# A change to a kernel

A Trainium2 kernel in raw Bass. Each change is traced through the code before it is run; then its result is given, and at the end why.

## The inputs

From the reference program:

~~~python
D_MODEL = 1024
BATCH = 1
SEQ = 512
DEPTH = 1
DEC_BATCH = 1
DEC_SEQ = 32
PAST_LEN = 256
CHUNK = 64
Q_BLOCK = 128
HG_HEADS = 4
HG_KDIM = 128
HG_VDIM = 128
HG_WIDTH = HG_HEADS * HG_KDIM
FOX_HEADS = 8
FOX_HEAD_DIM = 64
FOX_WIDTH = FOX_HEADS * FOX_HEAD_DIM
MIX_WIDTH = HG_WIDTH + FOX_WIDTH
IN_SPLITS = [HG_WIDTH, 2 * HG_WIDTH, 3 * HG_WIDTH, 4 * HG_WIDTH,
             4 * HG_WIDTH + FOX_WIDTH, 4 * HG_WIDTH + 2 * FOX_WIDTH, 4 * HG_WIDTH + 3 * FOX_WIDTH]
IN_COLS = 4 * HG_WIDTH + 3 * FOX_WIDTH + FOX_HEADS
N_EXPERTS = 16
N_GROUPS = 4
EXPERTS_PER_GROUP = N_EXPERTS // N_GROUPS
TOP_K = 2
D_EXPERT = 512
N_MOD = 6
FOX_F_BIAS_INIT = 3.0
EPS = 1e-6
kernel_name = 'hybrid_hgrn2_fox_moe_stream_step'
_drawn_inputs = setup_inputs
def setup_inputs(seed: int = 0) -> dict:
    key = jax.random.key(seed)
    ks = jax.random.split(key, 24)
    f32 = jnp.float32
    def nrm(k, shape, scale=1.0):
        return jax.random.normal(k, shape, f32) * scale
    d_in = D_MODEL ** -0.5
    return {
        'x_prompt': nrm(ks[0], (BATCH, SEQ, D_MODEL)),
        'x_sample': nrm(ks[1], (DEC_BATCH, DEC_SEQ, D_MODEL)),
        'cache_fox_k': nrm(ks[2], (DEPTH, DEC_BATCH, PAST_LEN, FOX_HEADS, FOX_HEAD_DIM)),
        'cache_fox_v': nrm(ks[3], (DEPTH, DEC_BATCH, PAST_LEN, FOX_HEADS, FOX_HEAD_DIM)),
        'cache_fox_logf': jax.nn.log_sigmoid(FOX_F_BIAS_INIT + nrm(ks[4], (DEPTH, DEC_BATCH, PAST_LEN, FOX_HEADS))),
        'state_hgrn': nrm(ks[5], (DEPTH, DEC_BATCH, HG_HEADS, HG_KDIM, HG_VDIM), 0.5),
        'c_prompt': nrm(ks[6], (BATCH, D_MODEL)),
        'c_sample': nrm(ks[7], (DEC_BATCH, D_MODEL)),
        'norm_mix_gain': 1.0 + nrm(ks[8], (DEPTH, D_MODEL), 0.02),
        'norm_ffn_gain': 1.0 + nrm(ks[9], (DEPTH, D_MODEL), 0.02),
        'w_ada': nrm(ks[10], (DEPTH, D_MODEL, N_MOD * D_MODEL), 0.5 * d_in),
        'b_ada': nrm(ks[11], (DEPTH, N_MOD * D_MODEL), 0.02),
        'w_in': nrm(ks[12], (DEPTH, D_MODEL, IN_COLS), d_in),
        'hg_lower_bounds': nrm(ks[13], (DEPTH, HG_WIDTH), 0.1),
        'hg_norm_gain': 1.0 + nrm(ks[14], (DEPTH, HG_WIDTH), 0.02),
        'fox_f_bias': FOX_F_BIAS_INIT + nrm(ks[15], (DEPTH, FOX_HEADS), 0.1),
        'fox_out_gain': 1.0 + nrm(ks[16], (DEPTH, FOX_WIDTH), 0.02),
        'w_out': nrm(ks[17], (DEPTH, MIX_WIDTH, D_MODEL), MIX_WIDTH ** -0.5),
        'w_router': nrm(ks[18], (D_MODEL, N_EXPERTS), d_in),
        'b_router': nrm(ks[19], (N_EXPERTS,), 0.01),
        'w_exp_gate': nrm(ks[20], (DEPTH, N_EXPERTS, D_MODEL, D_EXPERT), d_in),
        'w_exp_up': nrm(ks[21], (DEPTH, N_EXPERTS, D_MODEL, D_EXPERT), d_in),
        'w_exp_down': nrm(ks[22], (DEPTH, N_EXPERTS, D_EXPERT, D_MODEL), D_EXPERT ** -0.5),
        'final_norm_gain': 1.0 + nrm(ks[23], (D_MODEL,), 0.02),
    }
def setup_inputs(seed=0):
    import zlib
    import numpy as np
    out = dict(_drawn_inputs(seed))
    spreads = {}
    factors = {'state_hgrn': 8.0,
     'hg_norm_gain': 28.959,
     'fox_out_gain': 16.862,
     'final_norm_gain': 8.467,
     'norm_ffn_gain': 4.035}
    for name, (base, spread) in spreads.items():
        noise = np.random.default_rng([zlib.crc32(name.encode()), seed]).standard_normal(out[name].shape)
        drawn = base * np.exp(spread * noise) if base else spread * noise
        out[name] = jnp.asarray(drawn.astype(out[name].dtype))
    for name, factor in factors.items():
        out[name] = (out[name] * factor).astype(out[name].dtype)
    return out
~~~

## The kernel

This version passes the check below. Parts that the changes do not touch are left out, as marked.

~~~python
from contextlib import ExitStack
import concourse.bass as bass
from concourse import mybir
F32 = mybir.dt.float32
I32 = mybir.dt.int32
ALU = mybir.AluOpType
ACT = mybir.ActivationFunctionType
AX = mybir.AxisListType
P = 128
D = 1024
KT = D // P
SEQ, NDEC, PAST = 512, 32, 256
TOK = SEQ + NDEC
HALF = TOK // 2
NTILE = 5
ROWS = [P] * 4 + [NDEC]
HGH, HW = 4, 512
FH, FD = 8, 64
NE, NG, EPG = 16, 4, 4
# ... lines 20 to 26 left out
SLOT = 2048
# ... lines 28 to 35 left out
def build(nc, a, out):
    ctx = ExitStack()
    with ctx:
        def sb(name, shape, dt=F32):
            return ctx.enter_context(nc.sbuf_tensor(name, shape, dt))
        def sem(name):
            return ctx.enter_context(nc.semaphore(name))
        W = sb("weights", [P, 12 * SLOT])
        x = sb("x", [P, NTILE, D])
        hT = sb("hT", [P, KT, TOK])
        R = sb("R", [P, 18560])
        ident = sb("ident", [P, P])
        cpad = sb("cpad", [P, KT, 32])
        st = sb("stats", [P, 160])
        bank = [ctx.enter_context(nc.psum_tensor(f"bank{i}", [P, 512], F32)) for i in range(8)]
        def view(t, off, *shape):
            n = 1
            for s in shape:
                n *= s
            v = t[:, off:off + n]
            if len(shape) == 2:
                v = v.rearrange("p (a b) -> p a b", b=shape[1])
            if len(shape) == 3:
                v = v.rearrange("p (a b c) -> p a b c", b=shape[1], c=shape[2])
            return v
        hflat = hT[:, :, :].rearrange("p k t -> p (k t)")
        WA = 8 * SLOT
# ... lines 63 to 82 left out
        S = view(W, WA + 6656, HGH, P)
        hgain = view(W, WA + 7168, HW)
        lmask = view(W, WA + 7680, 6, 32)
        ip, it, ix = (view(W, WA + 6144 + 32 * n, 32).bitcast(I32) for n in range(3))
        mgt, mxf, mtmp = (view(W, WA + 6240 + 32 * n, 32) for n in range(3))
        h1 = [view(W, WA, D), view(W, WA + D, D)]
        fr = view(W, WA, TOK)
        ex = view(W, WA + 544, TOK)
        lg = view(W, WA + 1088, TOK)
        fkt = [view(W, WA + 1632, HW), view(W, WA + 2144, HW)]
        cf = view(W, WA + 3584, 800)
        msb = view(W, WA + 4608, HW)
        badd = view(W, WA + 5120, HW)
        ssel = view(W, WA + 2656, 800)
        lfo = view(W, WA + 3456, NTILE, FH)
        lpast = view(W, WA + 3496, 2, FH)
        fbias = view(W, WA + 3512, 1)
# ... lines 100 to 102 left out
        ckB = view(W, WA, FH, SEQ)
        ckS = view(W, 4 * SLOT, FH, PAST + NDEC)
        fgain = view(W, 4 * SLOT + 2304, HW)
        kc = view(hflat, 0, 2, HW)
        vc = view(hflat, D, 2, HW)
        kcT = view(hflat, 2 * D, 4, PAST)
# ... lines 109 to 112 left out
        oT = view(W, WA + 6144, 4, P)
        wff = view(W, WA + 7872, KT, FH)
        mod1 = view(R, 0, 2, 2 * D)
        mod2 = view(W, WA + 4096, 2, D)
# ... lines 117 to 124 stand in the diff
        ck_d = dram("ck_d", (FH, SEQ))
        cks_d = dram("cks_d", (FH, PAST + NDEC))
        h2_d = dram("h2_d", (TOK, D))
        y_d = dram("y_d", (2 * TOK, D))
        plan, where = [], {}
        def grp(name, b, eng):
            where[name] = len(plan)
            plan.append((name, b, eng))
        grp("cT", 0, "act")
        for i in range(NTILE):
            grp(f"hT{i}0", 2 + 2 * (i % 2), "act")
            grp(f"hT{i}1", 3 + 2 * (i % 2), "act")
# ... lines 137 to 159 left out
        for step, after in reversed(list(zip(range(-1, NTILE), (1, 4, 6, 8, 10, 11)))):
# ... lines 161 to 181 left out
        steps_of = [(n_q, q, c) for n_q, q in enumerate(QT) for c in range(4)]
# ... lines 183 to 192 left out
        for kind, n_q, q, c in fox:
# ... lines 194 to 202 left out
            if kind == "v" and c == 3:
                grp(f"fo{q}", 6, "dve")
            if kind == "o":
# ... lines 206 to 223 stand in the diff
        read_out = {"act": sem("act_read_out"), "dve": sem("dve_read_out")}
        rank, before, last = {}, {}, {}
        count = {"act": 0, "dve": 0}
# ... lines 227 to 231 left out
        def filled(eng, name):
            eng.wait_ge(pe_done, where[name] + 1)
        def taken(eng, name):
            who, n = rank[name]
            eng.wait_ge(read_out[who], n)
        order = {"act": [], "dve": []}
        def read(eng, name, ins):
            assert rank[name] == (eng, len(order[eng]) + 1), name
            order[eng].append(name)
            ins.then_inc(read_out[eng], 1)
# ... lines 242 to 244 left out
        s_x = [sem(f"x_in{i}") for i in range(NTILE)]
# ... lines 246 to 280 left out
        s_pexp = sem("fox_exp_ready")
        s_fq = sem("fox_squares_summed")
        s_fo = sem("fox_out_ready")
# ... lines 284 to 292 stand in the diff
        s_lx = sem("logits_centered")
        s_lex = sem("logits_exp")
        s_mk = sem("expert_mask_ready")
# ... lines 296 to 301 left out
        def vlink(dve, ins):
            steps["dve"] += 1
            ins.then_inc(s_dv, 1)
            dve.wait_ge(s_dv, steps["dve"])
# ... lines 306 to 345 left out
        def wslot(name, width):
            s, _, n, _ = loads[name]
            return view(W, s * SLOT, n * SLOT // width, width)
# ... lines 349 to 370 left out
        prb = view(R, T0, NTILE, NE)
# ... lines 372 to 428 left out
        def load_piece(sp, par, place, e, piece, two_before):
# ... lines 430 to 433 left out
            ks = dst.shape[1] // 2
            ks = slice((piece % 2) * ks, (piece % 2 + 1) * ks)
            sp.dma_start(dst[:, ks, :], src[:, ks, :]).then_inc(s_we[par][place % 2], 16)
        def load_x(sp):
            for i in range(4):
                sp.dma_start(x[:, i, :], a["x_prompt"][0, i * P:(i + 1) * P, :]).then_inc(s_x[i], 16)
            sp.dma_start(x[0:NDEC, 4, :], a["x_sample"][0]).then_inc(s_x[4], 16)
        @block.sync
        def _(sp):
# ... lines 443 to 447 left out
            for name, _, _ in ring:
# ... lines 449 to 456 left out
                if name.startswith("ada"):
                    r, k = int(name[3]), int(name[5])
                    sp.dma_start(wslot(name, SLOT)[:, 0, :], w_ada[:, k, r * SLOT:(r + 1) * SLOT]).then_inc(s_w[s], 16)
                elif name.startswith("wo"):
                    k = int(name[2])
                    sp.dma_start(wslot(name, D), w_out[:, 2 * k:2 * k + 2, :]).then_inc(s_w[s], 16)
                else:
                    sp.dma_start(wslot(name, HW), w_in[:, :, cols[name]:cols[name] + HW]).then_inc(s_w[s], 16)
            recent = [None, None]
            def first_pieces(e, places, pieces):
                for place, piece in zip(places, pieces):
                    load_piece(sp, e, place, e, piece, recent.pop(0))
                    recent.append((s_we[e][place % 2], 16 * (place // 2 + 1)))
            sp.wait_ge(s_fo, NTILE)
# ... lines 471 to 483 stand in the diff
            for gi in range(2):
                n = P if gi == 0 else NDEC
                sp.dma_start(gateF[0:n, gi, :], bcast(mod_d[gi, 5 * D:6 * D], n)).then_inc(s_ph3, 16)
# ... lines 487 to 502 left out
            with sp.Fori(1, NE // 3) as three:
                for par in range(3):
                    next_expert(par, three * 3 + par, three)
            next_expert(0, NE - 1, NE // 3)
            pairs = sp.value_load(base_i[0:1, NE + 1:NE + 2], min_val=NE, max_val=MAXT // 2)
# ... lines 508 to 510 left out
            def load_y(i):
                n = ROWS[i]
                sp.dma_start(ya[i][0:n, :], y_d[i * P:i * P + n, :]).then_inc(s_ya[i], 16)
                sp.dma_start(yb[i][0:n, :], y_d[TOK + i * P:TOK + i * P + n, :]).then_inc(s_ya[i], 16)
# ... lines 515 to 527 left out
        def _(pool):
# ... lines 529 to 539 left out
            def bias_rows(r):
                for gi in range(2):
                    pool.dma_start(badd[gi:gi + 97:32, :], bada[r]).then_inc(s_badd, 16)
            def mod_rows(r):
                taken(pool, f"ada{r}")
                for gi in range(2):
                    pool.dma_start(mod_d[gi, r * SLOT:(r + 1) * SLOT].rearrange("(j n) -> j n", j=4),
                                   msb[gi:gi + 97:32, :]).then_inc(s_modw, 16)
# ... lines 548 to 589 left out
            pool.dma_start(out["fox_logf_sample"][0, 0], lfo[0:NDEC, 4, :]).then_inc(s_lout, 16)
            pool.dma_start(ck_d, cf[0:8, 0:SEQ]).then_inc(s_ckw, 16)
            pool.dma_start(cks_d, cf[0:8, SEQ:SEQ + PAST + NDEC]).then_inc(s_ckw, 16)
# ... lines 593 to 607 left out
            pool.dma_start(ckS[0:NDEC].rearrange("p h t -> p (h t)"),
                           bcast(cks_d.rearrange("h t -> (h t)"), NDEC)).then_inc(s_ckr, 16)
# ... lines 610 to 612 left out
            def mask_future(q):
                blk = ckB[:, :, q * P:(q + 1) * P] if q < 4 else ckS[0:NDEC, :, PAST:]
# ... lines 615 to 627 left out
            taken(pool, "ho4")
            for gi in range(2):
                n = P if gi == 0 else NDEC
# ... lines 631 to 636 stand in the diff
            taken(pool, "ob4")
            pool.dma_start(wrt, a["w_router"].rearrange("(k p) e -> p k e", p=P)).then_inc(s_brt, 16)
            pool.dma_start(brt, bcast(a["b_router"], P)).then_inc(s_brt, 16)
# ... lines 640 to 648 left out
            for c in range(2):
                g.iota(entry[:, c * NTILE:(c + 1) * NTILE, 0], [[P, NTILE]], base=0, channel_multiplier=1,
                       allow_small_or_imprecise_dtypes=True)
# ... lines 652 to 677 stand in the diff
            last_quarter, last_y = pool.to_reg(4 * TOK - 1), pool.to_reg(8 * TOK - 1)
            h2_quarters = h2_d.rearrange("t (g d) -> (t g) d", g=4)
            y_quarters = y_d.rearrange("t (g d) -> (t g) d", g=4)
# ... lines 681 to 733 left out
        def _(act):
            A = nc.scalar
# ... lines 736 to 741 left out
            for i in range(NTILE):
                n = ROWS[i]
                act.wait_ge(s_x[i], 16)
                if i:
                    act.wait_ge(s_ss, i)
                A.activation(h1[0][0:n, :], x[0:n, i, :], ACT.Square, accum_out=st[0:n, i:i + 1]).then_inc(s_ss, 1)
# ... lines 748 to 774 left out
            for h in range(HGH):
# ... lines 776 to 778 left out
                A.activation(ex, ex, ACT.Ln, bias=1.0).then_inc(s_ln, 1)
                act.wait_ge(s_kx, h + 1)
                A.activation(kk[:, h, :], fr, ACT.Exp).then_inc(s_kk, 1)
# ... lines 782 to 795 left out
            def exp_levels(i):
                n = ROWS[i]
                for lv in levels(n):
                    seen["lv"] += 1
                    act.wait_ge(s_lv, seen["lv"])
                    A.activation(X[i % 2][:, lv, :, 0:n], X[i % 2][:, lv, :, 0:n], ACT.Exp).then_inc(s_le, 1)
            def exp_ends(i):
                n = ROWS[i]
                act.wait_ge(s_ke, i + 1)
                A.activation(E[i % 2][:, :, 0:n], bb[:, :, i * P:i * P + n], ACT.Exp).then_inc(s_le, 1)
                A.activation(kE[i % 2][:, :, 0:n], kE[i % 2][:, :, 0:n], ACT.Exp).then_inc(s_le, 1)
# ... lines 807 to 809 left out
            A.activation(ssel[0:8, 0:TOK], ssel[0:8, 0:TOK], ACT.Ln, bias=1.0).then_inc(s_ln, 1)
# ... lines 811 to 813 left out
            for item in schedule:
# ... lines 815 to 819 left out
                if item[0] == "hgrn":
                    i = item[1]
                    if i >= 0:
# ... lines 823 to 830 left out
                        for h in range(HGH):
                            A.activation(squares[0:n, h, :], bank[4][0:n, h * P:(h + 1) * P],
                                         ACT.Square, accum_out=st[0:n, 10 + 4 * i + h:11 + 4 * i + h]).then_inc(s_sq, 1)
                    if i + 2 < NTILE:
                        exp_ends(i + 2)
            def fox_squares(n_q):
# ... lines 837 to 841 left out
                A.activation(osq[0:n, :], foxo[0:n, q, :], ACT.Square, accum_out=st[0:n, 80 + n_q:81 + n_q]).then_inc(s_fq, 1)
            for kind, n_q, q, c in fox:
                n = ROWS[q]
                nb = q + 1 if q < 4 else 3
                L = (q + 1) * P if q < 4 else PAST + NDEC
                buf = 2 * (c % 2)
                if kind == "s":
                    if n_q == 3 and c == 0:
                        for j in range(2):
                            filled(act, f"kcT{j}")
                            read("act", f"kcT{j}", A.copy(kcT[:, :, j * P:(j + 1) * P], bank[7][:, :].rearrange("p (a b) -> p a b", a=4)))
                    for h in (2 * c, 2 * c + 1):
                        taken(act, f"s{q}{h}")
                        sums = 60 + 8 * (n_q % 2) + h
                        A.activation(pp[buf + h % 2][0:n, 0:L], pp[buf + h % 2][0:n, 0:L], ACT.Exp, bias=st[0:n, 50 + h:51 + h], scale=-1.0,
                                     accum_out=st[0:n, sums:sums + 1]).then_inc(s_pexp, 1)
                if kind == "t":
                    filled(act, f"t{q}{2 * c}")
                    src = bank[4][:, :].rearrange("p (a b) -> p a b", a=4)
                    if q < 4:
                        ins = A.copy(pT[buf][:, 0:nb, :], src[:, 0:nb, :])
                    else:
                        alink(act, A.copy(pT[buf][:, 0:2, 0:NDEC], src[:, 0:2, 0:NDEC]))
                        ins = A.copy(pT[buf][0:NDEC, 2, 0:NDEC], src[0:NDEC, 2, 0:NDEC])
# ... lines 866 to 869 left out
            for i in range(NTILE):
                n = ROWS[i]
                filled(act, f"m{i}0")
                if i == 0:
# ... lines 874 to 897 stand in the diff
            act.sem_inc(s_ye, 1)
            total = act.value_load(base_i[0:1, NE:NE + 1], min_val=2 * NE, max_val=MAXT)
            later_pairs = act.value_load(base_i[0:1, NE + 2:NE + 3], min_val=NE - 1, max_val=MAXT // 2 - 1)
            def silu(t):
                act.wait_ge(s_gu, t + 1)
                A.activation(hs, bank[2][:, 0:P], ACT.Silu).then_inc(s_sil, 1)
            def y_out(n, place):
                act.wait_ge(s_yd, n + 1)
                A.copy(ysb[:, bass.ds(place * QD, QD)], bank[6][:, 0:QD]).then_inc(s_ye, 1)
# ... lines 907 to 922 left out
            def gate_a(i):
                n = ROWS[i]
                act.wait_ge(s_ya[i], 32)
                A.activation(ya[i][0:n, :], ya[i][0:n, :], ACT.Copy, scale=gA[0:n, i:i + 1]).then_inc(s_ga, 1)
# ... lines 927 to 929 left out
            for i in range(NTILE):
                n = ROWS[i]
                if i + 3 < NTILE:
                    gate_a(i + 3)
                act.wait_ge(s_comb, i + 1)
# ... lines 935 to 947 stand in the diff
            vlink(dve, V.tensor_reduce(s5[1], prb, AX.X, ALU.add))
            vlink(dve, V.reciprocal(s5[1], s5[1]))
            vlink(dve, V.tensor_tensor(prb, prb, wide(s5[1]), ALU.mult))
            dve.wait_ge(s_brt, 32)
            vlink(dve, V.tensor_tensor(sel, prb, brt.unsqueeze(1).broadcast_to([P, NTILE, NE]), ALU.add))
            def ranks(values, rk):
                n = values.shape[1]
                greater, equal = (c[:, 0:n] for c in cmps)
                other, own = (values.unsqueeze(d).broadcast_to([P, n, EPG, EPG]) for d in (2, 3))
                V.tensor_tensor(greater, other, own, ALU.is_gt)
                vlink(dve, V.tensor_tensor(equal, other, own, ALU.is_equal))
                vlink(dve, V.tensor_tensor(equal, equal, before4.unsqueeze(1).broadcast_to([P, n, EPG, EPG]), ALU.mult))
# ... lines 960 to 967 left out
            vlink(dve, V.tensor_reduce(g20[1].rearrange("p n g -> p (n g)"), t80[1].rearrange(fours, j=EPG), AX.X, ALU.add))
            ranks(g20[1], g20[2])
            vlink(dve, V.tensor_scalar(g20[3], g20[2], 0.0, None, ALU.is_equal))
# ... lines 971 to 976 stand in the diff
            vlink(dve, V.tensor_scalar(cnt_i, cnt_i, -ET, None, ALU.bitwise_and))
            vlink(dve, V.tensor_scalar(tf[1], cnt_i, 1.0 / ET, 2.0, ALU.mult, ALU.max))
# ... lines 979 to 981 left out
            pb = bank[3][:, 0:NTILE * NE].rearrange("p (n e) -> p n e", e=NE)
            read("dve", "pos", V.tensor_tensor(t80[2], pb, tf[3].unsqueeze(1).broadcast_to([P, NTILE, NE]), ALU.add))
# ... lines 984 to 995 left out
            V.tensor_scalar(quarter_out, quarter, float(32 * TOK), None, ALU.add)
            V.tensor_tensor(row_hot, iota_r.unsqueeze(1).broadcast_to([P, 2 * NTILE, P]),
                            dst_r.unsqueeze(2).broadcast_to([P, 2 * NTILE, P]), ALU.is_equal)
            vlink(dve, V.tensor_tensor(tile_hot, iota_t.unsqueeze(1).broadcast_to([P, 2 * NTILE, MAXT + 2]),
                                       dst_t.unsqueeze(2).broadcast_to([P, 2 * NTILE, MAXT + 2]), ALU.is_equal))
            V.tensor_tensor(tile_entry, tile_hot.unsqueeze(3).broadcast_to([P, 2 * NTILE, MAXT + 2, 2]),
                            entry.unsqueeze(2).broadcast_to([P, 2 * NTILE, MAXT + 2, 2]), ALU.mult).then_inc(s_oh, 1)
            V.tensor_copy(ntile_i[0:1, :], tf[1][0:1, :])
            V.memset(base_i[0:1, 0:1], 0)
            vlink(dve, V.tensor_copy(base_i[0:1, 1:NE + 1], tf[2][0:1, :]))
            vlink(dve, V.tensor_scalar(base_i[0:1, NE + 1:NE + 2], tf[2][0:1, NE - 1:NE], 1.0, None, ALU.add))
            vlink(dve, V.tensor_scalar(base_i[0:1, NE + 1:NE + 2], base_i[0:1, NE + 1:NE + 2], 1, None, ALU.arith_shift_right))
            vlink(dve, V.tensor_scalar(base_i[0:1, NE + 2:NE + 3], base_i[0:1, NE + 1:NE + 2], -1.0, None, ALU.add))
# ... lines 1009 to 1026 left out
        def _(dve):
            V = nc.vector
            def rstd(y, ss, width):
                n, w = y.shape[0], y.shape[1]
                v, t = st[0:n, 110:110 + w], st[0:n, 118:118 + w]
                vlink(dve, V.tensor_scalar(v, ss, 1.0 / width, EPS, ALU.mult, ALU.add))
                yi = y.bitcast(I32)
                vlink(dve, V.tensor_scalar(yi, v.bitcast(I32), 1, None, ALU.logical_shift_right))
                vlink(dve, V.tensor_scalar(yi, yi, -1.0, float(0x5f3759df), ALU.mult, ALU.add))
                for _ in range(3):
                    if w == 1:
                        vlink(dve, V.scalar_tensor_tensor(t, y, v, y, ALU.mult, ALU.mult))
                    else:
                        vlink(dve, V.tensor_tensor(t, y, y, ALU.mult))
                        vlink(dve, V.tensor_tensor(t, t, v, ALU.mult))
                    vlink(dve, V.tensor_scalar(t, t, -0.5, 1.5, ALU.mult, ALU.add))
                    vlink(dve, V.tensor_tensor(y, y, t, ALU.mult))
# ... lines 1044 to 1055 left out
            for i in range(NTILE):
# ... lines 1057 to 1059 left out
                V.tensor_scalar(h1[i % 2][0:n, :], x[0:n, i, :], st[0:n, 5 + i:6 + i], None, ALU.mult).then_inc(s_h1, 1)
# ... lines 1061 to 1070 left out
            for gi in range(2):
                sc = modT[:, gi, KT:]
# ... lines 1073 to 1082 left out
            for h in range(HGH):
# ... lines 1084 to 1091 left out
                V.tensor_tensor(fr, lg, fr, ALU.subtract).then_inc(s_kx, 1)
# ... lines 1093 to 1118 left out
            def end_exponents(i):
                n = ROWS[i]
                bt = bb[:, :, i * P:i * P + n]
                V.tensor_tensor(kE[i % 2][:, :, 0:n], bt[:, :, n - 1:n].broadcast_to([P, HGH, n]), bt, ALU.subtract).then_inc(s_ke, 1)
# ... lines 1123 to 1147 left out
            V.scalar_tensor_tensor(lf[0:8, SEQ + PAST:], cf[0:8, SEQ:TOK], 0.0, ssel[0:8, SEQ:TOK], ALU.min, ALU.subtract).then_inc(s_lf, 1)
# ... lines 1149 to 1234 left out
            for kind, n_q, q, c in fox:
# ... lines 1236 to 1239 left out
                if kind == "s":
# ... lines 1241 to 1243 left out
                    for h in (2 * c, 2 * c + 1):
# ... lines 1245 to 1248 left out
                        read("dve", f"s{q}{h}", V.tensor_tensor_reduce(pp[buf + h % 2][0:n, 0:L], bank[buf + h % 2][0:n, 0:L], cb[0:n, h, 0:L],
                                                                       -float(FD) ** -0.5, 3e38, ALU.add, ALU.min, st[0:n, 50 + h:51 + h]))
                if kind == "t":
# ... lines 1252 to 1255 left out
                    else:
                        vlink(dve, V.tensor_copy(pT[buf + 1][:, 0:2, 0:NDEC], src[:, 0:2, 0:NDEC]))
                        ins = V.tensor_copy(pT[buf + 1][0:NDEC, 2, 0:NDEC], src[0:NDEC, 2, 0:NDEC])
# ... lines 1259 to 1265 left out
            rstd(st[:, 85:90], st[:, 80:85], HW)
            for i in range(NTILE):
                n, c = ROWS[i], 85 + QT.index(i)
                V.scalar_tensor_tensor(foxo[0:n, i, :], foxo[0:n, i, :], st[0:n, c:c + 1], fgain[0:n, :], ALU.mult, ALU.mult).then_inc(s_fo, 1)
            for i in range(NTILE):
                n = ROWS[i]
                filled(dve, f"m{i}1")
                read("dve", f"m{i}1", V.tensor_copy(hT[:, 4:8, i * P:i * P + n],
                                                    bank[(1, 3)[i % 2]][:, :].rearrange("p (k t) -> p k t", k=4)[:, :, 0:n]))
            dve.wait_ge(s_mod1, 80)
            for gi in range(2):
# ... lines 1277 to 1300 stand in the diff
            read("dve", "y40", ins)
            dve.wait_ge(s_x[4], 32)
            taken(dve, "y40")
# ... lines 1304 to 1314 stand in the diff
            def reorder_rows(t, place):
                dve.wait_ge(s_gath[0], t // 2 * 16 + 16)
                if not isinstance(t, int) or t:
# ... lines 1318 to 1338 left out
            def combine(i):
                n, gi = ROWS[i], i // 4
# ... lines 1341 to 1343 left out
                V.tensor_tensor(A_, A_, gateF[0:n, gi, :], ALU.mult).then_inc(s_gated, 1)
            def roots(first, stop):
                dve.wait_ge(s_fsq, stop)
                rstd(st[:, 105 + first:105 + stop], st[:, 100 + first:100 + stop], D)
# ... lines 1348 to 1376 left out
        def _(pe):
            T = nc.tensor
            issued = []
            def begin(name):
                if before[name]:
                    taken(pe, before[name])
            def end(name, ins):
                assert where[name] == len(issued), (name, len(issued), plan[len(issued)])
                issued.append(name)
                ins.then_inc(pe_done, 1)
# ... lines 1387 to 1402 left out
            def turned(name, b, src, n, blocks):
                begin(name)
                for j in range(blocks):
                    ins = T.transpose(chunk(bank[b])[:, j, 0:n], src[0:n, j * P:(j + 1) * P], ident[0:n, 0:n])
                end(name, ins)
# ... lines 1408 to 1545 left out
            for kind, n_q, q, c in fox:
# ... lines 1547 to 1551 left out
                if kind == "s":
# ... lines 1553 to 1560 left out
                    for h in pair:
                        begin(f"s{q}{h}")
                    for h in pair:
                        hr = slice(FD * (h % 2), FD * (h % 2) + FD)
                        lhs, b = fqT[hr, c, qc], bank[buf + h % 2]
                        if q < 4:
                            ins = T.matmul(b[0:n, 0:(q + 1) * P], lhs, fkT[hr, c, 0:(q + 1) * P], start=True, stop=True)
                        else:
                            T.matmul(b[0:n, 0:PAST], lhs, kcT[hr, c, :], start=True, stop=True)
                            ins = T.matmul(b[0:n, PAST:PAST + n], lhs, fkT[hr, c, qc], start=True, stop=True)
                        end(f"s{q}{h}", ins)
                if kind == "t":
                    for h in pair:
                        begin(f"t{q}{h}")
                        pe.wait_ge(s_pexp, 8 * n_q + h + 1)
                        tb = chunk(bank[4 + h % 2])
                        for j, w in enumerate(widths):
                            ins = T.transpose(tb[0:w, j, 0:n], pp[buf + h % 2][0:n, j * P:j * P + w], ident[0:n, 0:n])
                        end(f"t{q}{h}", ins)
                if kind == "v":
                    if c == 0 and before[f"fo{q}"]:
                        taken(pe, before[f"fo{q}"])
                    ins = fox_values(pe, T, n_q, q, c)
                    if c == 3:
                        end(f"fo{q}", ins)
                if kind == "o":
                    begin(f"ob{q}")
                    taken(pe, f"fo{q}")
                    for j in range(4):
                        ins = T.transpose(chunk(bank[7])[0:n, j, :], oT[:, j, 0:n], ident[:, :])
                    end(f"ob{q}", ins)
# ... lines 1592 to 1597 stand in the diff
                turned(f"m{i}1", (1, 3)[i % 2], foxo[:, i, :], n, 4)
            taken(pe, "m40")
# ... lines 1600 to 1642 stand in the diff
            flat = msk6.rearrange("p n e -> p (n e)")
            ends = (NTILE + 1) * NE
            T.matmul(bank[3][:, 0:ends], tri, flat, start=True, stop=False)
            for j in range(1, NTILE + 1):
                ins = T.matmul(bank[3][:, j * NE:ends], ones, flat[:, 0:ends - j * NE], start=False, stop=(j == NTILE))
            end("pos", ins)
            begin("tab")
            pe.wait_ge(s_oh, 1)
            for j in range(2 * NTILE):
                ins = T.matmul(bank[5][:, 0:2 * (MAXT + 2)], row_hot[:, j, :], tile_entry[:, j, :, :].rearrange("p t c -> p (t c)"),
                               start=(j == 0), stop=(j == 2 * NTILE - 1))
            end("tab", ins)
# ... lines 1655 to 1657 left out
            def gate_up(par, t):
# ... lines 1659 to 1661 left out
                for k in range(KT):
                    for j in range(4):
                        ins = T.matmul(bank[2][32 * j:32 * j + 32, 0:2 * P].rearrange("p (w f) -> p w f", w=2), XT[:, k, :],
                                       W2[:, :, k, j * P:(j + 1) * P], start=(k == 0), stop=(k == KT - 1))
                ins.then_inc(s_gu, 1)
            def down(par, n):
# ... lines 1668 to 1670 left out
                for f in range(FT):
                    for j in range(4):
                        ins = T.matmul(bank[6][32 * j:32 * j + 32, 0:QD], heT[:, f, :], Wd[:, f, j * QD:(j + 1) * QD],
# ... lines 1674 to 1719 left out
~~~

## The check

Each version is built for the chip and then run in the instruction-level simulator with its race detector on. The run must end, and the outputs must be finite and agree with the reference within bounds. A version can fail by a data race, a semaphore race, a deadlock, NaN or inf, wrong values, a read of memory that it has not written, or a refusal by the build. The simulator fills memory that was never written with NaN and refuses most reads of bytes that still belong to an earlier tile. The race detector takes semaphore waits and drains, with what follows from them, as order. Queue order serves between TensorE's matmuls and transposes, except in the row-tile case below; on another engine it does not order a compute instruction's write after an earlier compute instruction's read, whatever the distance. It also counts as data races, when nothing orders them, two engines on one PSUM bank and 32-partition quadrant, reads included; two matmuls from different row tiles of one tiling mode into one bank and quadrant; and two Pool instructions in which different Q7 cores both read or both write the same 16 partitions, the cores being counted from each operand's start partition. A wait on an engine's compute instruction covers its earlier compute instructions. Most reads of SBUF or PSUM bytes last written under another tensor's name are refused, padding included.

## Change 1, to the kernel above

~~~diff
--- before.py
+++ after.py
@@ -117,8 +117,13 @@
         ngain = view(W, WA + 7168, D)
         wrt = view(R, 5776, KT, NE)
         gt = [view(W, WA + 3072, 512), view(W, WA + 3584, 512)]
+        mrow = view(R, 6000, P)
+        mfT = view(R, 6128, 5, KT)
+        wrt2 = view(R, 6168, 2, KT, NE)
+        shift_lg = view(R, 6424, 2, NE)
         h2 = [view(R, 6528 + n * D, D) for n in range(NTILE)]
-        h2T = [view(W, WA + 6144, KT, P), view(W, WA + 7168, KT, P)]
+        x2T = [view(W, WA + 6144, KT, P), view(W, WA + 7168, KT, P)]
+        FFN = [4, 0, 1, 2, 3]
         def dram(name, shape, dt=F32):
             return nc.dram_tensor(name, shape, dt, kind="Internal").ap()
         mod_d = dram("mod_d", (2, 6 * D))
@@ -206,18 +211,23 @@
                 grp(f"ob{q}", 7, "dve")
         for i in range(NTILE):
             grp(f"m{i}0", (0, 2)[i % 2], "act")
+        grp("mfT", 4, "act")
         for i in range(NTILE):
             grp(f"m{i}1", (1, 3)[i % 2], "dve")
-        for i in range(NTILE):
-            for c in range(2 if i < 4 else 1):
-                grp(f"y{i}{c}", 4 + (2 * i + c) % 4, "dve")
-            if i >= 2:
-                grp(f"r{i - 2}0", 0, "act")
-                grp(f"r{i - 2}1", 1, "act")
-        for i in (3, 4):
-            grp(f"r{i}0", 0, "act")
-            grp(f"r{i}1", 1, "act")
-        grp("lg", 2, "dve")
+        grp("y40", 4, "dve")
+        grp("shift_lg", 2, "dve")
+        for i in range(4):
+            for c in range(2):
+                if c == 0:
+                    grp(f"r{FFN[i]}0", 0, "act")
+                    grp(f"r{FFN[i]}1", 1, "act")
+                else:
+                    grp(f"lg{FFN[i]}", 2, "dve")
+                    if i == 3:
+                        grp("r30", 0, "act")
+                grp(f"y{i}{c}", 4 + (2 * i + c + 1) % 4, "dve")
+        grp("r31", 1, "act")
+        grp("lg3", 2, "dve")
         grp("pos", 3, "dve")
         grp("tab", 5, "dve")
         pe_done = sem("pe_done")
@@ -284,9 +294,9 @@
         s_mod1 = sem("mod12_in")
         s_x2 = sem("x2_half_ready")
         s_x2q = sem("x2_squares_summed")
-        s_h2a = sem("h2_scaled")
         s_h2 = sem("h2_ready")
-        s_h2s = sem("h2_sample_ready")
+        s_mrow = sem("mod_rows_in")
+        s_wrt2 = sem("router_weights_modulated")
         s_h2w = [sem(f"h2_stored{i}") for i in range(2)]
         s_brt = sem("router_weights_in")
         s_rc = sem("routing_constants_ready")
@@ -471,13 +481,15 @@
             sp.wait_ge(s_vout, 16 * NTILE)
             first_pieces(0, range(4), (0, 1, 4, 5))
             first_pieces(2, range(3), (5, 4, 3))
-            filled(sp, "y40")
+            filled(sp, "y31")
             first_pieces(0, (4, 5), (2, 3))
             first_pieces(1, (0, 1), (0, 1))
             sp.wait_ge(s_x2, 2 * NTILE)
             first_pieces(1, (2, 3), (2, 3))
-            filled(sp, "lg")
-            first_pieces(1, (4, 5), (4, 5))
+            filled(sp, "lg3")
+            first_pieces(1, (4,), (5,))
+            sp.wait_ge(s_h2, NTILE)
+            first_pieces(1, (5,), (4,))
             both(sp, s_h2w)
             sp.wait_ge(s_gath[0], 16)
             first_pieces(2, range(3, 6), (0, 1, 2))
@@ -631,6 +643,9 @@
                 pool.dma_start(mod1[0:n, gi, :], bcast(mod_d[gi, SLOT:2 * SLOT], n)).then_inc(s_mod1, 16)
                 pool.dma_start(mod2[0:n, gi, :], bcast(mod_d[gi, 4 * D:5 * D], n)).then_inc(s_mod1, 16)
             pool.dma_start(ngain, bcast(a["norm_ffn_gain"][0], P)).then_inc(s_mod1, 16)
+            for gi in range(2):
+                pool.dma_start(mrow[16 * gi:16 * gi + 16, :], mod_d[gi, 3 * D:5 * D].rearrange("(r q) -> r q", q=P)).then_inc(s_mrow, 16)
+            pool.dma_start(mrow[32:40, :], a["norm_ffn_gain"].rearrange("l (k q) -> (l k) q", q=P)).then_inc(s_mrow, 16)
             for n, q in enumerate(QT[1:]):
                 taken(pool, f"s{QT[n]}{FH - 1}")
                 mask_future(q)
@@ -652,26 +667,10 @@
                 ins = g.iota(entry[:, c * NTILE:(c + 1) * NTILE, 1], [[P, NTILE]], base=(c - 8) * TOK, channel_multiplier=1,
                              allow_small_or_imprecise_dtypes=True)
             ins.then_inc(s_rc, 1)
-            def residual(i):
-                n = ROWS[i]
-                pool.wait_ge(s_x[i], 32)
-                for c in range(2):
-                    taken(pool, f"y{i}{c if i < 4 else 0}")
-                    xs = x[0:n, i, c * 512:(c + 1) * 512]
-                    g.tensor_tensor(xs, xs, gt[c][0:n, :], ALU.add).then_inc(s_x2, 1)
-            def shift_h2(i):
-                n, gi = ROWS[i], i // 4
-                pool.wait_ge(s_h2a, i + 1)
-                g.tensor_tensor(h2[i][0:n, :], h2[i][0:n, :], mod1[0:n, gi, D:2 * D], ALU.add).then_inc(s_h2, 1)
-                pool.wait_ge(s_h2, i + 1)
-                pool.dma_start(h2_d[i * P:i * P + n, :], h2[i][0:n, :]).then_inc(s_h2w[i % 2], 16)
-            residual(0)
-            for i in range(1, 4):
-                residual(i)
-                shift_h2(i - 1)
-            shift_h2(3)
-            pool.wait_ge(s_h2s, 1)
-            pool.dma_start(h2_d[SEQ:TOK, :], h2[4][0:NDEC, :]).then_inc(s_h2w[0], 16)
+            for m, i in enumerate(FFN):
+                n = ROWS[i]
+                pool.wait_ge(s_h2, m + 1)
+                pool.dma_start(h2_d[i * P:i * P + n, :], h2[i][0:n, :]).then_inc(s_h2w[m % 2], 16)
             pool.wait_ge(s_rd, 1)
             later_pairs = pool.value_load(base_i[0:1, NE + 2:NE + 3], min_val=NE - 1, max_val=MAXT // 2 - 1)
             both(pool, s_h2w)
@@ -874,24 +873,28 @@
                     filled(act, "ob4")
                 read("act", f"m{i}0", A.copy(hT[:, 0:4, i * P:i * P + n],
                                              bank[(0, 2)[i % 2]][:, :].rearrange("p (k t) -> p k t", k=4)[:, :, 0:n]))
-            def square_x2(i):
-                n = ROWS[i]
-                act.wait_ge(s_x2, 2 * i + 2)
+            filled(act, "mfT")
+            read("act", "mfT", A.copy(mfT, bank[4][:, 0:5 * KT].rearrange("p (r k) -> p r k", k=KT)))
+            def square_x2(m):
+                i = FFN[m]
+                n = ROWS[i]
+                act.wait_ge(s_x2, 2 * m + 2)
                 A.activation(h2[i][0:n, :], x[0:n, i, :], ACT.Square, accum_out=st[0:n, 90 + i:91 + i]).then_inc(s_x2q, 1)
-            def h2_turned(i):
-                n = ROWS[i]
-                if i == 0:
+            def x2_turned(m, c):
+                i = FFN[m]
+                n = ROWS[i]
+                if m == 0 and c == 0:
                     act.wait_ge(s_sout, 32)
-                for c in range(2):
-                    filled(act, f"r{i}{c}")
-                    read("act", f"r{i}{c}", A.copy(h2T[i % 2][:, 4 * c:4 * c + 4, 0:n],
-                                                   bank[c][:, :].rearrange("p (k t) -> p k t", k=4)[:, :, 0:n]))
-            square_x2(0)
-            square_x2(1)
-            for i in range(NTILE):
-                h2_turned(i)
-                if i + 2 < NTILE:
-                    square_x2(i + 2)
+                filled(act, f"r{i}{c}")
+                read("act", f"r{i}{c}", A.copy(x2T[m % 2][:, 4 * c:4 * c + 4, 0:n],
+                                               bank[c][:, :].rearrange("p (k t) -> p k t", k=4)[:, :, 0:n]))
+            for m in range(4):
+                square_x2(m)
+                x2_turned(m, 0)
+                x2_turned(m, 1)
+            x2_turned(4, 0)
+            square_x2(4)
+            x2_turned(4, 1)
             act.wait_ge(s_lx, 1)
             A.activation(prb, prb, ACT.Exp).then_inc(s_lex, 1)
             act.wait_ge(s_rd, 1)
@@ -935,13 +938,7 @@
                 if i:
                     act.wait_ge(s_fsq, i)
                 A.activation(jk[0:n, :], x[0:n, i, :], ACT.Square, accum_out=st[0:n, 100 + i:101 + i]).then_inc(s_fsq, 1)
-        def route(dve, V):
-            vlink(dve, V.memset(prb, 0.0))
-            filled(dve, "lg")
-            lb = bank[2][:, 0:NTILE * NE].rearrange("p (n e) -> p n e", e=NE)
-            vlink(dve, V.tensor_copy(prb[:, 0:4, :], lb[:, 0:4, :]))
-            read("dve", "lg", V.tensor_copy(prb[0:NDEC, 4, :], lb[0:NDEC, 4, :]))
-            taken(dve, "lg")
+        def route(dve, V, last_h2):
             vlink(dve, V.tensor_reduce(s5[0], prb, AX.X, ALU.max))
             V.tensor_tensor(prb, prb, wide(s5[0]), ALU.subtract).then_inc(s_lx, 1)
             dve.wait_ge(s_lex, 1)
@@ -971,6 +968,7 @@
             vlink(dve, V.tensor_tensor(msk4, msk4, g20[3].rearrange("p n g -> p (n g)").unsqueeze(2).broadcast_to([P, NTILE * NG, EPG]), ALU.mult))
             vlink(dve, V.memset(msk[32:64, 4, :], 0.0))
             V.memset(msk[64:128, 4, :], 0.0).then_inc(s_mk, 1)
+            last_h2()
             dve.wait_ge(s_mk, 1)
             filled(dve, "pos")
             vlink(dve, V.tensor_scalar(cnt_i, bank[3][:, NTILE * NE:(NTILE + 1) * NE], float(ET - 1), None, ALU.add))
@@ -1277,24 +1275,43 @@
                 n = P if gi == 0 else NDEC
                 sc = mod2[0:n, gi, :]
                 ins = V.scalar_tensor_tensor(sc, sc, 1.0, ngain[0:n, :], ALU.add, ALU.mult)
+            taken(dve, "mfT")
+            for gi in range(2):
+                sc = mfT[:, 2 * gi + 1, :]
+                ins = V.scalar_tensor_tensor(sc, sc, 1.0, mfT[:, 4, :], ALU.add, ALU.mult)
             vlink(dve, ins)
-            def scale_h2(i):
+            dve.wait_ge(s_brt, 32)
+            for gi in range(2):
+                ins = V.tensor_tensor(wrt2[:, gi], wrt, mfT[:, 2 * gi + 1, :].unsqueeze(2).broadcast_to([P, KT, NE]), ALU.mult)
+            ins.then_inc(s_wrt2, 1)
+            vlink(dve, V.memset(prb, 0.0))
+            def add_output(m, c):
+                i = FFN[m]
+                filled(dve, f"y{i}{c}")
+                read("dve", f"y{i}{c}", V.tensor_tensor(gt[c], bank[4 + (2 * i + c + 1) % 4][:, :],
+                                                        mod1[:, 0, c * 512:(c + 1) * 512], ALU.mult))
+                taken(dve, f"y{i}{c}")
+                xs = x[:, i, c * 512:(c + 1) * 512]
+                dve.wait_ge(s_x[i], 32)
+                V.tensor_tensor(xs, xs, gt[c], ALU.add).then_inc(s_x2, 1)
+            def x2_rstd(m):
+                i = FFN[m]
+                dve.wait_ge(s_x2q, m + 1)
+                rstd(st[0:ROWS[i], 95 + i:96 + i], st[0:ROWS[i], 90 + i:91 + i], D)
+            def make_h2(m):
+                i = FFN[m]
                 n, gi = ROWS[i], i // 4
-                dve.wait_ge(s_x2q, i + 1)
-                rstd(st[0:n, 95 + i:96 + i], st[0:n, 90 + i:91 + i], D)
-                V.scalar_tensor_tensor(h2[i][0:n, :], x[0:n, i, :], st[0:n, 95 + i:96 + i], mod2[0:n, gi, :],
-                                       ALU.mult, ALU.mult).then_inc(s_h2a, 1)
-            for i in range(4):
-                for c in range(2):
-                    filled(dve, f"y{i}{c}")
-                    if i:
-                        dve.wait_ge(s_x2, 2 * (i - 1) + c + 1)
-                    read("dve", f"y{i}{c}", V.tensor_tensor(gt[c], bank[4 + (2 * i + c) % 4][:, :],
-                                                            mod1[:, 0, c * 512:(c + 1) * 512], ALU.mult))
-                if i:
-                    scale_h2(i - 1)
+                vlink(dve, V.scalar_tensor_tensor(h2[i][0:n, :], x[0:n, i, :], st[0:n, 95 + i:96 + i], mod2[0:n, gi, :],
+                                                  ALU.mult, ALU.mult))
+                V.tensor_tensor(h2[i][0:n, :], h2[i][0:n, :], mod1[0:n, gi, D:2 * D], ALU.add).then_inc(s_h2, 1)
+            def logits(m):
+                i = FFN[m]
+                n, gi = ROWS[i], i // 4
+                filled(dve, f"lg{i}")
+                read("dve", f"lg{i}", V.scalar_tensor_tensor(prb[0:n, i, :], bank[2][0:n, i * NE:(i + 1) * NE], st[0:n, 95 + i:96 + i],
+                                                             shift_lg[0:n, gi, :], ALU.mult, ALU.add))
+                taken(dve, f"lg{i}")
             filled(dve, "y40")
-            dve.wait_ge(s_x2, 8)
             for j in range(4):
                 ins = V.tensor_tensor(gt[j // 2][0:32, (j % 2) * 256:(j % 2) * 256 + 256], bank[4][32 * j:32 * j + 32, 0:256],
                                       mod1[0:32, 1, j * 256:(j + 1) * 256], ALU.mult)
@@ -1304,11 +1321,19 @@
             for c in range(2):
                 xs = x[0:NDEC, 4, c * 512:(c + 1) * 512]
                 V.tensor_tensor(xs, xs, gt[c][0:NDEC, :], ALU.add).then_inc(s_x2, 1)
-            scale_h2(3)
-            scale_h2(4)
-            dve.wait_ge(s_h2a, NTILE)
-            V.tensor_tensor(h2[4][0:NDEC, :], h2[4][0:NDEC, :], mod1[0:NDEC, 1, D:2 * D], ALU.add).then_inc(s_h2s, 1)
-            route(dve, V)
+            filled(dve, "shift_lg")
+            read("dve", "shift_lg", V.tensor_copy(shift_lg, bank[2][:, 96:96 + 2 * NE].rearrange("p (g e) -> p g e", e=NE)))
+            taken(dve, "shift_lg")
+            dve.wait_ge(s_x2, 2)
+            for m in range(1, NTILE):
+                add_output(m, 0)
+                x2_rstd(m - 1)
+                make_h2(m - 1)
+                logits(m - 1)
+                add_output(m, 1)
+            x2_rstd(4)
+            logits(4)
+            route(dve, V, lambda: make_h2(4))
             dve.wait_ge(s_rd, 1)
             dve.sem_inc(s_he, 1)
             total = dve.value_load(base_i[0:1, NE:NE + 1], min_val=2 * NE, max_val=MAXT)
@@ -1592,6 +1617,9 @@
             for i in range(NTILE):
                 n = ROWS[i]
                 turned(f"m{i}0", (0, 2)[i % 2], G[:, i, :], n, 4)
+            begin("mfT")
+            pe.wait_ge(s_mrow, 48)
+            end("mfT", T.transpose(bank[4][:, 0:5 * KT], mrow[0:40, :], ident[0:40, 0:40]))
             for i in range(NTILE):
                 n = ROWS[i]
                 pe.wait_ge(s_fo, i + 1)
@@ -1600,43 +1628,55 @@
             taken(pe, "m41")
             for k in range(4):
                 loaded(pe, f"wo{k}")
-            def turn_h2(i):
-                pe.wait_ge(*((s_h2, i + 1) if i < 4 else (s_h2s, 1)))
-                for c in range(2):
-                    turned(f"r{i}{c}", c, h2[i][:, c * 512:(c + 1) * 512], ROWS[i], 4)
-            def router(i):
-                n = ROWS[i]
-                if i == 0:
-                    begin("lg")
-                    pe.wait_ge(s_brt, 32)
-                taken(pe, f"r{i}0")
-                taken(pe, f"r{i}1")
-                for k in range(KT):
-                    ins = T.matmul(bank[2][0:n, i * NE:(i + 1) * NE], h2T[i % 2][:, k, 0:n], wrt[:, k, :], start=(k == 0), stop=(k == KT - 1))
-                if i == NTILE - 1:
-                    end("lg", ins)
-            for i in range(4):
-                for c in range(2):
-                    b = bank[4 + (2 * i + c) % 4]
+            def turn_x2(m, c):
+                i = FFN[m]
+                pe.wait_ge(s_x2, 2 * m + c + 1)
+                turned(f"r{i}{c}", c, x[:, i, c * 512:(c + 1) * 512], ROWS[i], 4)
+            def router(m, c):
+                i = FFN[m]
+                n = ROWS[i]
+                taken(pe, f"r{i}{c}")
+                for k in range(4 * c, 4 * c + 4):
+                    ins = T.matmul(bank[2][0:n, i * NE:(i + 1) * NE], x2T[m % 2][:, k, 0:n], wrt2[:, i // 4, k, :],
+                                   start=(k == 0), stop=(k == KT - 1))
+                if c == 1:
+                    end(f"lg{i}", ins)
+            def project(i, c, ks):
+                if ks[0] == 0:
                     begin(f"y{i}{c}")
-                    for k in range(KT):
-                        ins = T.matmul(b[:, :], hT[:, k, i * P:(i + 1) * P], wslot(f"wo{k // 2}", D)[:, k % 2, c * 512:(c + 1) * 512],
-                                       start=(k == 0), stop=(k == KT - 1))
+                b = bank[4 + (2 * i + c + 1) % 4]
+                for k in ks:
+                    ins = T.matmul(b[:, :], hT[:, k, i * P:(i + 1) * P], wslot(f"wo{k // 2}", D)[:, k % 2, c * 512:(c + 1) * 512],
+                                   start=(k == 0), stop=(k == KT - 1))
+                if ks[-1] == KT - 1:
                     end(f"y{i}{c}", ins)
-                if i == 3:
-                    router(0)
-                if i >= 2:
-                    turn_h2(i - 2)
             begin("y40")
             for k in range(KT):
                 for j in range(4):
                     ins = T.matmul(bank[4][32 * j:32 * j + 32, 0:256], hT[:, k, SEQ:], wslot(f"wo{k // 2}", D)[:, k % 2, j * 256:(j + 1) * 256],
                                    start=(k == 0), stop=(k == KT - 1))
             end("y40", ins)
-            router(1)
-            for i in range(2, NTILE):
-                turn_h2(i)
-                router(i)
+            begin("shift_lg")
+            pe.wait_ge(s_wrt2, 1)
+            for gi in range(2):
+                for k in range(KT):
+                    ins = T.matmul(bank[2][:, 96 + gi * NE:96 + (gi + 1) * NE], mfT[:, 2 * gi, k:k + 1].broadcast_to([P, P]), wrt[:, k, :],
+                                   start=(k == 0), stop=(k == KT - 1))
+            end("shift_lg", ins)
+            for i in range(4):
+                project(i, 0, range(0, 4))
+                turn_x2(i, 0)
+                turn_x2(i, 1)
+                project(i, 0, range(4, KT))
+                project(i, 1, range(0, 4))
+                router(i, 0)
+                router(i, 1)
+                if i == 3:
+                    turn_x2(4, 0)
+                project(i, 1, range(4, KT))
+            router(4, 0)
+            turn_x2(4, 1)
+            router(4, 1)
             begin("pos")
             pe.wait_ge(s_mk, 1)
             pe.wait_ge(s_rc, 1)
~~~

### Trace

1. The diff in order, what each hunk touches.
- Views: `mrow` R 6000..6127, `mfT` 6128..6167, `wrt2` 6168..6423, `shift_lg` 6424..6455, `x2T`, and `FFN = [4, 0, 1, 2, 3]`.
- Plan: `mfT` bank 4; `y40` bank 4; `shift_lg` bank 2; `lg4, lg0, lg1, lg2, lg3` bank 2; `r` groups banks 0 and 1; `y{i}{c}` on bank 4 + (2i+c+1)%4.
- Semaphores: `s_h2a` and `s_h2s` go; `s_mrow` and `s_wrt2` come.
- SP: piece waits move to `y31`, `lg3` and `s_h2`.
- Pool: three `mrow` DMAs; `residual` and `shift_h2` go; stores follow FFN order.
- ACT: `mfT` copy, `square_x2`, `x2_turned`.
- DVE: `wrt2`, `add_output`, `x2_rstd`, `make_h2`, `logits`, and `route` taking `last_h2`.
- PE: `mfT` transpose, `shift_lg` matmuls, split `project`, split `router`.

2. Do the new R views overlap? `wrt` ends at 5776 + 128 = 5904, and `mrow` starts at 6000. The others abut up to 6456, and `h2` starts at 6528. They are disjoint among themselves. What earlier held R 6000..6455 stands in omitted lines.

3. Does PE issue match the plan, as `assert where[name] == len(issued)` demands? For i=0: `r40`, `r41`, `y00`, `lg4`, `y01`. For i=3: `r20`, `r21`, `y30`, `lg2`, `r30`, `y31`, then `r31`, `lg3`. The plan emits the same, so the assertion holds.

4. Reader order. ACT reads `m00..m40`, `mfT`, `r40`, `r41`, `r00` and so on to `r31`. DVE reads the `m{i}1` groups, `y40`, `shift_lg`, `y00`, `lg4`, `y01`, ..., `y30`, `lg2`, `y31`, `lg3`, `pos`. Both agree with plan order by engine.

5. Is `gt` rewritten too early on DVE? `gt[0]` of the sample is covered by `dve.wait_ge(s_x2, 2)`. From m=1 to m=2, the many `vlink` waits in `rstd` follow the add that read `gt[0]`, and a wait covers earlier instructions. For `gt[1]`, the `rstd` of the next trip lies between. Closed.

6. Is `x2T[m % 2]` overwritten while PE reads it? For m=2, ACT waits `filled` on `r10`, which PE issues after `router(0, 1)` and trip 1's router. The transposes follow those matmuls in TensorE order, so m=2 is safe. For m=4, `r30` is issued after `router(3, 1)`, hence after the m=2 readers. `x2T[1]` lies over `ngain`, whose DVE reads precede the s_x2 increments. Closed.

7. Could the waits lock up? `y40` needs `hT`, weights and, through `begin`, ACT's read of `mfT` on bank 4. DVE then gives s_x2 = 2, which `turn_x2(0, 0)` and `turn_x2(0, 1)` need (1 and 2). Trip 1 needs 3 and 4: `y00` and `y01` are issued before it. `turn_x2(4, 0)` needs 9, given by `add_output(4, 0)` after `y30`, already issued. `turn_x2(4, 1)` needs 10, given after `y31` and `logits(3)`, both issued. No cycle appears here.

8. Bank 2 had one `lg` group, opened with `begin("lg")` and read once. Now it is read by DVE between PE writes. Who orders them? `router` contains only `taken(pe, f"r{i}{c}")`; it calls no `begin(f"lg{i}")`. The other waits must therefore supply the order.

9. Middle trip, `router(1, 0)` against the DVE read of `lg4`. PE waits for `r00` taken. ACT reads it after `square_x2(1)`, which waits s_x2 >= 4. The fourth increment is the add in `add_output(1, 1)`, after `logits(0)` read bank 2. The chain logits, s_x2 = 4, ACT, PE orders this pair. The same holds for m=2 and m=3 (s_x2 6 and 8).

10. First trip, `router(0, 0)` against the `shift_lg` read. PE waits for `r40` taken. ACT's square needs s_x2 >= 2, and the transpose needs s_x2 >= 1. DVE gives both in the sample adds, then only afterwards runs `filled(dve, "shift_lg")` and `V.tensor_copy(shift_lg, bank[2][:, 96:96 + 2 * NE]...)`. So nothing puts that copy before the matmul. Does a neighbouring wait help? `begin("y00")` concerns bank 5 and `begin("y01")` bank 6, earlier users both; `r40` and `r41` concern banks 0 and 1 and their `m` groups. None waits on the `shift_lg` read.

11. The pair: TensorE writes `bank[2][0:32, 64:80]`, VectorE reads `bank[2][:, 96:128]`. Columns differ, but bank 2 and quadrant 0 are shared. The Trainium skill, "PSUM — Partial Sum Buffer", says a different address in the same bank and quadrant still collides, and that PSUM must be semaphore-guarded by bank and quadrant. This pair is unordered.

12. Last trip, `router(4, 0)`. PE waits `r30` taken. ACT calls `x2_turned(4, 0)` before `square_x2(4)`, so the wait for 10 is not in front. The transpose needs only s_x2 >= 9, from `add_output(4, 0)`. DVE then does `x2_rstd(3)`, `make_h2(3)` and only then `logits(3)`, which reads bank 2 for `lg2`. PE meanwhile needs no DVE event before writing `bank[2][:, 48:64]`. This is a second unordered pair, across all four quadrants, and with the long `rstd` chain it can overlap in time.

13. Does the `start=True` in `router` spoil finished logits? It clears bits, not data, and each earlier column group is complete. Each group's own halves run without another bank 2 `start` between them. Values are sound apart from the conflict.

14. Remaining places. `wrt2` is guarded by `s_wrt2`; `mrow` by `pe.wait_ge(s_mrow, 48)`, three DMAs of 16. `make_h2` overwrites ACT's squares after s_x2q >= m+1. `make_h2(4)` in `route` feeds s_h2 = 5 for SP and Pool; before it DVE waits for nothing that either issues after its wait for s_h2 = 5. The transpose [40, 128] to [128, 40] has legal shapes. `prb` rows beyond 32 of tile 4 come from the memset, which is `vlink`ed.

15. Weighing: the plan, the counts and the values trace clean. The missing wait ahead of the bank 2 router matmuls leaves two PE-write and DVE-read pairs without order, first at `router(0, 0)` against the `shift_lg` copy, then at `router(4, 0)` against the `lg2` read. The forecast is a PSUM bank conflict reported as a data race.

Verdict before the run: it fails with a data race (chance of passing: 8 in 100).

### Result

The version failed with a data race.

~~~text
PsumBankConflict: PSUM bank conflict (core 0): PE WRITE(bank2) and the earlier DVE READ(bank2) both use PSUM bank 2, partitions 0-31, and nothing orders them: the earlier instruction is DVE instruction #539 and engine PE is only synchronized with DVE instructions through #538.
Prior Instruction I-2334 : DVE TensorCopy wait:S[pe_done]>=202 out=[dt.float32@R_set+6424:[[18560, 128], [1, 32]]] in=[dt.float32@bank2_set+96:[[512, 128], [1, 32]]]  update:S[dve_read_out]++1
Current Instruction I-4758 :  PE Matmult wait:S[act_read_out]>=71 out=[dt.float32@bank2_set+64:[[512, 32], [1, 16]]] in=[dt.float32@R_set+6296:[[18560, 128], [1, 16]], dt.float32@weights_set+22528:[[24576, 128], [1, 32]]] start_tensor_calc=True stop_tensor_calc=False tile_size=(128, 32) tile_position=(0, 0) 
  F
~~~

## Trying a fix

Steps 10 and 11 found this pair: DVE #539 is the `shift_lg` copy of bank 2 columns 96..127, and the PE write at offset 64 is `router(0, 0)`. Each router group must wait for bank 2's previous reader, which also closes the pair in step 12.

~~~diff
--- before.py
+++ after.py
@@ -1636,4 +1636,6 @@
                 i = FFN[m]
                 n = ROWS[i]
+                if c == 0:
+                    begin(f"lg{i}")
                 taken(pe, f"r{i}{c}")
                 for k in range(4 * c, 4 * c + 4):
~~~

`begin` makes `lg4` wait for the `shift_lg` read and each later group for the logits read before it, so both open pairs gain order. No count or plan entry changes. The new risk is a lock: `router(4, 0)` now waits for `logits(3)`, which needs `y30` and `lg2`, both issued earlier, so none appears. A fault in views or loads placed by left-out lines could still show, which keeps some doubt. Chance of passing: 77 in 100.

The patched version passed the check.

The pass confirms that `begin` puts the router write after the read, in the reported pair and in step 12's, without a deadlock; the patched version was not run on a chip. It cures the fault. "Each router group must wait" is too wide: step 9 already orders the three middle trips, so by that reading `begin` at m = 0 and m = 4 would do, which was not run. What `before` holds comes from left-out lines.

## Why change 1 failed

The rule is the PSUM page's: two engines on one bank and 32-partition quadrant need an order, even at different columns. By that page an actual overlap on a chip raises `PSUM_COLLISION` and can corrupt the read; whether these two would overlap in time was not run. Before the change, bank 2 held one `lg` group, opened once by `begin("lg")` and read after its last matmul.

The trace in hindsight. The forecast before the first run was right, and steps 10 and 11 decided it, with the right columns and quadrant 0. Step 8's "read once" is inexact: the old `route` read the group with two `tensor_copy` instructions, both after `filled(dve, "lg")`. The thresholds 1, 2, 9 and 10 of `s_x2` in steps 7, 10 and 12 hold when recounted. Step 12's second pair follows from the code but was not reported, as the message names one pair; the patched version orders it too. Step 2 leaves the earlier use of R open on left-out lines; the pass reported no fault there.

To carry over. When one PSUM group is split into several in the same bank and quadrant, check that each new group's matmuls and the other engine's read of the previous group are ordered, one way or the other. A wait on an increment made before that read does not cover it, and disjoint columns do not help.
